# A change to a kernel

A Trainium2 kernel in raw Bass. Each change is traced through the code before it is run; then its result is given, and at the end why.

## The inputs

From the reference program:

~~~python
D_MODEL = 1024
BATCH = 1
SEQ = 1024
DEPTH = 1
DEC_BATCH = 1
DEC_SEQ = 512
PAST_LEN = 128
MIX_WIDTH = D_MODEL
HEAD_DIM = 64
D_FOURIER = MIX_WIDTH // 2
D_LRU = MIX_WIDTH - D_FOURIER
N_FOURIER_HEADS = D_FOURIER // HEAD_DIM
N_LRU_HEADS = D_LRU // HEAD_DIM
D_IN = D_FOURIER + 2 * D_LRU
CONV_WIDTH = 4
CONV_PAD_LEFT = 2
CONV_PAD_RIGHT = CONV_WIDTH - 1 - CONV_PAD_LEFT
LRU_C = 8.0
D_FF = 4 * D_MODEL
N_MOD = 6
EPS = 1e-6
kernel_name = "hybrid_fnet_rglru_adaln_encoder"
_drawn_inputs = setup_inputs
def setup_inputs(seed: int = 0) -> dict:
    key = jax.random.key(seed)
    ks = jax.random.split(key, 24)
    f32 = jnp.float32
    nrm = lambda k, shape, scale: (jax.random.normal(k, shape, f32) * scale).astype(f32)
    a0 = jax.random.uniform(ks[18], (DEPTH, 2, D_LRU), f32, 0.9, 0.999)
    return {
        "x_prompt": nrm(ks[0], (BATCH, SEQ, D_MODEL), 1.0),
        "x_sample": nrm(ks[1], (DEC_BATCH, DEC_SEQ, D_MODEL), 1.0),
        "c_prompt": nrm(ks[2], (BATCH, D_MODEL), 1.0),
        "c_sample": nrm(ks[3], (DEC_BATCH, D_MODEL), 1.0),
        "g_mix": 1.0 + nrm(ks[4], (DEPTH, D_MODEL), 0.02),
        "g_mlp": 1.0 + nrm(ks[5], (DEPTH, D_MODEL), 0.02),
        "w_mod": nrm(ks[6], (DEPTH, D_MODEL, N_MOD * D_MODEL), 0.5 * D_MODEL ** -0.5),
        "b_mod": nrm(ks[7], (DEPTH, N_MOD * D_MODEL), 0.02),
        "w_in": nrm(ks[8], (DEPTH, D_MODEL, D_IN), D_MODEL ** -0.5),
        "w_fourier": nrm(ks[9], (DEPTH, N_FOURIER_HEADS, HEAD_DIM, HEAD_DIM), HEAD_DIM ** -0.5),
        "conv_w": nrm(ks[10], (DEPTH, CONV_WIDTH, D_LRU), 0.5),
        "conv_b": nrm(ks[11], (DEPTH, D_LRU), 0.02),
        "w_rgate": nrm(ks[12], (DEPTH, 2, N_LRU_HEADS, HEAD_DIM, HEAD_DIM), HEAD_DIM ** -0.5),
        "b_rgate": nrm(ks[13], (DEPTH, 2, N_LRU_HEADS, HEAD_DIM), 0.02),
        "w_igate": nrm(ks[14], (DEPTH, 2, N_LRU_HEADS, HEAD_DIM, HEAD_DIM), HEAD_DIM ** -0.5),
        "b_igate": nrm(ks[15], (DEPTH, 2, N_LRU_HEADS, HEAD_DIM), 0.02),
        "lru_lambda": jnp.log(a0) - jnp.log1p(-a0),
        "w_out": nrm(ks[16], (DEPTH, MIX_WIDTH, D_MODEL), MIX_WIDTH ** -0.5),
        "w_ff1": nrm(ks[17], (DEPTH, D_MODEL, D_FF), D_MODEL ** -0.5),
        "w_ff2": nrm(ks[19], (DEPTH, D_FF, D_MODEL), D_FF ** -0.5),
        "g_final": 1.0 + nrm(ks[20], (D_MODEL,), 0.02),
    }
def setup_inputs(seed=0):
    import zlib
    import numpy as np
    out = dict(_drawn_inputs(seed))
    spreads = {}
    factors = {'g_mix': 8.0,
     'g_mlp': 18.057,
     'conv_b': 3.863,
     'b_rgate': 23.038,
     'b_igate': 8.0,
     'g_final': 8.049}
    for name, (base, spread) in spreads.items():
        noise = np.random.default_rng([zlib.crc32(name.encode()), seed]).standard_normal(out[name].shape)
        drawn = base * np.exp(spread * noise) if base else spread * noise
        out[name] = __import__('jax').numpy.asarray(drawn.astype(out[name].dtype))
    for name, factor in factors.items():
        out[name] = (out[name] * factor).astype(out[name].dtype)
    return out
~~~

## The kernel

This version passes the check below. Parts that the changes do not touch are left out, as marked.

~~~python
from contextlib import ExitStack
import numpy as np
import concourse.bass as bass
from concourse import mybir
F32 = mybir.dt.float32
F32R = mybir.dt.float32r
ALU = mybir.AluOpType
ACT = mybir.ActivationFunctionType
AX = mybir.AxisListType
P = 128
CH = 512
SEQS = (1024, 512)
# ... lines 13 to 39 left out
P1, P5, P6, P2, P7, P3, P4 = range(7)
U2, C11, B11, C22, B22, C12, B12, T1, T3, T2, T4 = range(1, 12)
HI_ORDER = ((P1, P2, P3, P5, P6, P7, P4), (P1, P5, P6, P2, P3, P7, P4))
# ... lines 43 to 53 left out
SUM_AT = ({P5: 1, P6: 2, P7: 3, P4: 4}, {P5: 1, P6: 2, P4: 3, P7: 4})
# ... lines 55 to 80 left out
def build_encoder(nc, vec_d, xT_d, w_mod_d, w_mod1_d, w_in_d, w_gate_d, w_four_d, w_out_d, w_ff1_d, w_ff2_d,
# ... lines 82 to 352 left out
    w1_sum, w1_hi_done, w1_lo_done = sem("w1_sum"), sem("w1_hi_done"), sem("w1_lo_done")
# ... lines 354 to 423 left out
    def _(sp):
# ... lines 425 to 524 left out
        def load_w2(n):
            j, g = divmod(n, GF)
            for at, b in enumerate(W2_PARTS[j]):
                m = first_load(n) + at
                if m < RAWS:
                    sp.wait_ge(ff1_mm, 7 * (NJ - 1) + (P1, P7, P7, P3, P7, P6)[m] + 1)
# ... lines 531 to 539 left out
        def load_hin(n):
            j, g = divmod(n, GF)
            if n < 3:
                sp.wait_ge(ff1_mm, 7 * (NJ - 1) + (P5, P3, P6)[n] + 1)
# ... lines 544 to 627 left out
    def _(pe):
# ... lines 629 to 859 left out
        def ff1_product(q, i):
            o = 7 * q + i
            own = 2 * (q % 2)
            buf = {P1: own, P6: own, P7: own, P4: own, P5: 1, P2: 2 - own, P3: 3}[i] * 2 * CH
# ... lines 864 to 875 left out
            elif i == P3:
                after(pe, hid_step, NHID * (q - 1) + C12)
            else:
                pe.wait_ge(ff1_copy, 4 * q + {P6: 1, P7: 2, P4: 3}[i])
            _, c0, c1 = JOBS[q]
            parts = [part for part in range(2) if c0 <= CH * part < c1]
            for part in parts:
# ... lines 883 to 886 left out
                for kk in range(FT):
                    w = slice(kk * P, (kk + 1) * P)
                    m = three_more(out, w1_hi[o % 4][:, w], w1_lo[o % 4][:, w], v_hi[:, kk], v_lo[:, kk],
                                   i in (P1, P5, P2, P3) and kk == 0, kk == FT - 1)
# ... lines 891 to 972 left out
    def _(act):
# ... lines 974 to 1257 left out
        def token_hi(i, part):
            v, v_hi, _ = token_operand(i, part)
            if i in (P1, P2, P3):
                act.wait_ge(hhi_done, (2 * NN if part else NN + (2 if i == P3 else 1)) * KD)
# ... lines 1262 to 1264 left out
        def split_w1_hi(q, i):
            o = 7 * q + i
            if o < 4:
                act.wait_ge(out_mm, 2 * KD + 3)
            else:
                act.wait_ge(ff1_mm, o - 3)
            if i in (P1, P2, P4):
                b = {P1: A11, P2: A12, P4: A22}[i]
                act.wait_ge(ld_w1[b], 16 * (q + 1))
                src = w1_raw[b]
            else:
                act.wait_ge(w1_sum, 4 * q + {P5: 1, P6: 2, P7: 3, P3: 4}[i])
                src = w1_s2 if i == P6 else w1_s[o % 4]
            act.activation(w1_hi[o % 4][:], src[:], ACT.Copy).then_inc(w1_hi_done, 1)
# ... lines 1279 to 1296 left out
        for n in range(NN, 2 * NN):
# ... lines 1298 to 1303 left out
            for k in range(1, KD):
# ... lines 1305 to 1307 left out
                elif n == NN + 2 and k == 2:
                    token_hi(P3, 0)
                    split_w1_hi(0, P1)
                    token_hi(P5, 0)
                elif n == NN + 2 and k == 3:
                    token_hi(P6, 0)
                elif n == NN + 2 and k == 4:
                    token_hi(P7, 0)
                    split_w1_hi(0, P5)
                elif n == NN + 2 and k == 5:
                    split_w1_hi(0, P6)
                    split_w1_hi(0, P2)
                elif n == NN + 2 and k == 6:
                    token_hi(P4, 0)
                square(n, k)
        def split_w2_hi(n):
            m = first_load(n)
            if n < 2:
                act.wait_ge(ff1_mm, 7 * (NJ - 1) + (P1, P7)[n] + 1)
            else:
                act.wait_ge(ff2_mm, NU * (n - 1))
            if W2_ADDS[n // GF]:
                act.wait_ge(w2_sum, sums_before(n + 1))
            else:
                act.wait_ge(ld_w2[m % RAWS], loaded(m))
            m += 2 if n // GF == 1 else 0
            act.activation(w2_hi[n % 2][:], w2_raw[m % RAWS][:], ACT.Copy).then_inc(w2_hi_done, 1)
        def split_hin_hi(n):
            act.wait_ge(ld_hin[n % 3], 16 * (n // 3 + 1))
            if n < 2:
                act.wait_ge(ff1_mm, 7 * (NJ - 1) + (P6, P3)[n] + 1)
            elif n == 2:
                for j in range(7):
                    act.wait_ge(st_hid[j], 16 * NJ)
            else:
                act.wait_ge(ff2_mm, NU * (n - 2))
            act.activation(hin_hi[n % 3][:], hin[n % 3][:], ACT.Copy).then_inc(hin_hi_done, 1)
        def fin_square(h, e):
            d = FT * (1 - e // 4) + DD[e % 4]
            j = (3, 4, 5, 6)[2 * h + e // 4]
            act.wait_ge(ff2_evac, NU * j + (e - 3 if h and e > 3 else UNITS_OF[e % 4]))
            if e == 0:
                after(act, norm_mm, (2 * NN + h) * h)
            elif e > 2:
                act.wait_ge(fin_added, 7 * h + e - 2)
            elif h > 0:
                act.wait_ge(fin_added, 7)
            size = CH if h and e > 3 else HTOK
            act.activation((fin_acc if e == 0 else fin_sq[e % 2])[:, 0:size], x2[:, d, h * HTOK:h * HTOK + size],
                           ACT.Square).then_inc(fin_sqd, 1)
        def small_square(u, i):
            d = DD[2 * u] + i
            if u == 1 and i == 0:
                act.wait_ge(last_evac, 1)
            else:
                act.wait_ge(ff2_evac, NU * 6 + 5 + u)
            act.activation(fin_b[:, 2 * u + i], x2[:, d, HTOK + CH:T], ACT.Square).then_inc(small_sqd, 1)
        def fin_root(h):
            act.wait_ge(norm_mm, 2 * NN + h + 1)
            after(act, rstd_done, (2 * NN + h) * h)
            act.activation(sd_half[:], bank[6][:, 0:6], ACT.Sqrt, bias=eps[:], scale=1.0 / D).then_inc(sd_done, 1)
        ff1_out(0, P1, S_B11, T1)
        split_w1_hi(0, P7)
        root(2 * NN - 1)
        diagonals(2 * NN - 1)
        split_w1_hi(0, P3)
        ff1_out(0, P6, S_T3, T2)
        split_w1_hi(0, P4)
        modulate(2 * NN - 1, range(4))
        split_w1_hi(1, P1)
        ff1_out(0, P7, S_B22, T2)
        modulate(2 * NN - 1, range(4, KD))
        token_hi(P1, 1)
        split_w1_hi(1, P5)
        token_hi(P5, 1)
        split_w1_hi(1, P6)
        first_relu_square(S_B11, B11, 1)
        first_relu_square(S_T3, B12, 3)
        ff1_out(0, P4, S_B21, T4)
        for q in range(1, NJ):
            ff1_out(q, P1, S_B11, T1)
            if q == 1:
                token_hi(P6, 1)
                split_w1_hi(1, P2)
# ... lines 1392 to 1401 stand in the diff
                ff1_out(q, P7, S_B22, T2)
            if q + 1 < NJ:
                split_w1_hi(q + 1, P1)
            else:
                split_w2_hi(0)
                split_hin_hi(0)
            if q > 1:
                ff1_out(q, P7, S_B22, T2)
            if q + 1 < NJ:
                split_w1_hi(q + 1, P5)
                split_w1_hi(q + 1, P6)
            if q == REST:
                split_w1_hi(q + 1, P2)
            ff1_out(q, P4, S_B21, T4)
            if q + 1 < NJ and q != REST:
                split_w1_hi(q + 1, P2)
        for n in range(NSTEP):
            if n + 1 < NSTEP - 1:
                split_w2_hi(n + 1)
                split_hin_hi(n + 1)
            if n in (17, 21):
                for e in range(4):
                    fin_square((n - 17) // 4 // 2, 4 * ((n - 17) // 4) + e)
            elif n == 22:
                fin_root(0)
            elif n == 25:
                split_hin_hi(n + 2)
                for e in range(3):
                    fin_square(1, e)
                split_w2_hi(n + 2)
                fin_square(1, 3)
                for d in range(KD - NPOOL, KD):
                    act.wait_ge(fin_sqd, KD + 4)
                    act.activation(x2[:, d, HTOK:HTOK + CH], x2[:, d, HTOK:HTOK + CH], ACT.Identity,
                                   scale=vec[:, V_GFIN + d:V_GFIN + d + 1]).then_inc(scaled, 1)
                for d in range(KD - NSMALL, KD):
                    act.activation(x2[:, d, HTOK + CH:T], x2[:, d, HTOK + CH:T], ACT.Identity,
                                   scale=vec[:, V_GFIN + d:V_GFIN + d + 1]).then_inc(scaled, 1)
        for e in range(4, 8):
            fin_square(1, e)
        act.wait_ge(norm_mm, 2 * NN + 2)
        act.activation(fin_diag[:, 0:CH], bank[6][:], ACT.Sqrt, bias=eps[:], scale=1.0 / D).then_inc(sd_done, 1)
        act.wait_ge(big_r, 1)
        act.activation(bank[6][:], fin_r[:], ACT.Copy).then_inc(big_ps, 1)
        for u in range(2):
            for i in range(2):
                small_square(u, i)
        act.wait_ge(norm_mm, 2 * NN + 3)
        act.activation(sd_half[:, 0:2], bank[7][:, 0:2], ACT.Sqrt, bias=eps[:], scale=1.0 / D).then_inc(sd_done, 1)
        act.wait_ge(norm_bc, 2 * NN + 3)
        act.activation(fin_s[:], bank[3][:, 0:QC], ACT.Copy).then_inc(small_r, 1)
    @block.vector
    def _(dve):
        own = [0]
        def mark(ins):
            own[0] += 1
            ins.then_inc(dve_own, 1)
            return own[0]
        def chain(ins):
            own[0] += 1
            ins.then_inc(dve_own, 1)
            dve.wait_ge(dve_own, own[0])
        def add_square(n, k):
            after(dve, sq_added, adds_v(n) + k - 1)
            dve.wait_ge(sq_done, n * KD + k + 1)
            dve.tensor_tensor(n_acc[:], n_acc[:], n_sq[k % 2][:], ALU.add).then_inc(sq_added, 1)
        def rstd(n):
            dve.wait_ge(sd_done, n + 1)
            after(dve, rstd_done, n)
            dve.reciprocal(rc[:], sd[:]).then_inc(rc_done, 1)
        def amplitude(dst, g, scale):
            for s in range(2):
                m = dve.scalar_tensor_tensor(dst[:, :, s], mod[:, scale, :, s], 1.0, vec[:, g:g + KD], ALU.add,
                                             ALU.mult)
            m.then_inc(amp_set, 1)
        def mod_columns(r):
            dve.wait_ge(mod_tr, NQ + r)
            src = bank[NBK][:].rearrange("p (b i h s) -> p i h b s", b=4, i=2, h=2)
            bm = vec[:, V_BMOD + 2 * r * KD:V_BMOD + 2 * (r + 1) * KD].rearrange("p (i h b) -> p i h b", i=2, h=2)
            dst = mod[:, 2 * r:2 * r + 2, :, :].rearrange("p i (h b) s -> p i h b s", h=2)
# ... lines 1482 to 1774 left out
        def token_sum(step, part):
            v = {i: token_operand(i, part)[0] for i in range(7)}
            dve.wait_ge(hhi_done, (2 * NN - 1 + part) * KD)
            after(dve, op_sum, 4 * part + SUM_AT[part][(P5, P6, P7, P4)[step - 1]] - 1)
            if step == 1:
                dve.wait_ge(st_x[1 if part else 0], 16)
                m = dve.tensor_tensor(v[P5], v[P7], v[P1], ALU.subtract)
            elif step == 2:
                if part == 0:
                    dve.wait_ge(st_x[2], 16)
                m = dve.tensor_tensor(v[P6], v[P3], v[P5], ALU.subtract)
            elif step == 3:
                m = dve.tensor_tensor(v[P7], v[P3], v[P7], ALU.subtract)
# ... lines 1788 to 1791 left out
        def token_lo(i, part):
# ... lines 1793 to 1795 left out
            dve.wait_ge(op_sum, 4 * part + {P1: 1, P5: 2, P6: at[P4], P2: at[P4], P7: at[P7], P3: at[P7], P4: at[P4]}[i])
# ... lines 1797 to 1829 left out
        def hid_out(q, step):
# ... lines 1831 to 1847 left out
            elif step == C12:
                dve.wait_ge(ff1_mm, 7 * q + P3 + 1)
# ... lines 1850 to 1878 left out
        def w1_add(q, i):
            o = 7 * q + i
            dve.wait_ge(ff1_mm, o - 3)
            dve.wait_ge(w1_sum, 4 * q + (2 if i == P7 else 3))
            if i == P7:
# ... lines 1884 to 1951 left out
        token_lo(P7, 0)
        rstd(2 * NN - 1)
        token_lo(P3, 0)
# ... lines 1955 to 1972 left out
        token_lo(P7, 1)
        token_lo(P3, 1)
        token_lo(P4, 1)
        hid_out(0, T4)
        for q in range(1, NJ):
# ... lines 1978 to 1983 left out
            if q == REST:
                w1_add(q + 1, P7)
                w1_add(q + 1, P3)
# ... lines 1987 to 2037 left out
    def _(pool):
# ... lines 2039 to 2077 left out
        def w1_add(q, i):
# ... lines 2079 to 2098 left out
            elif i == P7:
# ... lines 2100 to 2112 left out
        def w2_split_lo(n):
            m = first_load(n) + (2 if n // GF == 1 else 0)
            if n < 2:
                pool.wait_ge(ff1_mm, 7 * (NJ - 1) + (P2, P3)[n] + 1)
# ... lines 2117 to 2120 left out
        for q in range(NJ):
# ... lines 2122 to 2127 left out
            if q != REST + 1:
                w1_add(q, P7)
                w1_add(q, P3)
            w1_split_lo(q, P7)
            w1_split_lo(q, P3)
# ... lines 2133 to 2193 left out
~~~

## The check

Each version is built for the chip and then run in the instruction-level simulator with its race detector on. The run must end, and the outputs must be finite and agree with the reference within bounds. A version can fail by a data race, a semaphore race, a deadlock, NaN or inf, wrong values, a read of memory that it has not written, or a refusal by the build. The simulator fills memory that was never written with NaN and refuses most reads of bytes that still belong to an earlier tile.

## Change 1, to the kernel above

~~~diff
--- before.py
+++ after.py
@@ -1392,10 +1392,13 @@
                 first_relu_square(S_B22, B22, 5)
                 token_hi(P2, 1)
                 token_hi(P3, 1)
+                split_w1_hi(1, P7)
+                split_w1_hi(1, P3)
                 token_hi(P7, 1)
                 token_hi(P4, 1)
-            split_w1_hi(q, P7)
-            split_w1_hi(q, P3)
+            else:
+                split_w1_hi(q, P7)
+                split_w1_hi(q, P3)
             ff1_out(q, P6, S_T3, T2)
             split_w1_hi(q, P4)
             if q == 1:
~~~

### Trace

1. The single hunk is in the ACT block, in the loop `for q in range(1, NJ)`, inside the `if q == 1` branch. `split_w1_hi(1, P7)` and `split_w1_hi(1, P3)` move ahead of `token_hi(P7, 1)` and `token_hi(P4, 1)`. For q > 1 both splits stay, now under `else`. Buffers: `w1_hi[o % 4]`, `w1_s[o % 4]`, the token operands of part 1. Semaphores: `ff1_mm`, `w1_sum`, `w1_hi_done`, and whatever `token_hi` waits for and increments at P7 and P4 (its tail is left out).

2. Pairing of the `else`. It sits at the indent of `if q == 1:`, directly after that branch's last line `token_hi(P4, 1)`. So q == 1 runs P7 and P3 once each, and q > 1 runs them once each. The number of `w1_hi_done` increments is unchanged, and their order is P1, P5, P6, P2, P7, P3, P4 as before.

3. ACT order at q = 1 before: P2 split, relu squares, token_hi P2, P3, P7, P4, split P7, split P3, ff1_out P6. After: token_hi P2, P3, split P7, split P3, token_hi P7, P4, ff1_out P6. The question is whether split P7 or P3 waits for something that needs token_hi(P7, 1) or token_hi(P4, 1).

4. Indices: P1=0, P5=1, P6=2, P2=3, P7=4, P3=5, P4=6. For q=1, P7 gives o=11 and waits `ff1_mm >= 8`; P3 gives o=12 and waits `ff1_mm >= 9`. `ff1_mm` counts products: product o finished means o+1. So 8 means product (1, P1), o=7; 9 means (1, P5), o=8.

5. Which token operands do those products need? The job list `JOBS` is left out, but `parts = [part for part in range(2) if c0 <= CH * part < c1]` selects parts per job, and token_hi of part 1 is issued around q=0 and q=1. The product for q=1 may use part 1. Product (1, P1) needs operand P1 of part 1; (1, P5) needs P5 of part 1. `token_hi(P1, 1)` and `token_hi(P5, 1)` are issued before the loop, ahead of `first_relu_square`. Neither needs P7 or P4.

6. Could `ff1_mm` 8 or 9 be held by an earlier product that needs part 1 of P7 or P4? Products 0 to 6 belong to q=0. If job 0 spanned part 1, product (0, P6) would need `token_hi(P6, 1)`, issued at q=1 after `ff1_out(1, P1, ...)`; and `ff1_out(0, P6, S_T3, T2)` comes earlier on ACT, so job 0 cannot span part 1. That closes the q=0 products by the printed order.

7. Product (1, P1) and (1, P5) also wait for PSUM buffers. `ff1_out(1, P1, S_B11, T1)` stands at the head of the q=1 trip, and consumes product 7; so product 7 is already complete when the moved split is reached. For product 8, the buffer of P5 is `1 * 2 * CH`; its waits are in left-out lines. Does it need an ACT step later than the moved place? The unchanged `split_w1_hi(1, P3)` waits for 9 ahead of `ff1_out(1, P6)`, and the only ACT work between old and new place is the two token splits, which serve P7 and P4 operands and write no bank of P5.

8. The `w1_sum` waits: P7 needs `4*1 + 3 = 7`, P3 needs 8. Pool runs `w1_add(q, P7)` and `w1_add(q, P3)` for q=1 unless `q == REST + 1`; otherwise DVE does them inside its q == REST trip. If REST were 0, DVE's loop from 1 would never issue them, so REST is at least 1 and q=1 sums come from Pool. DVE's form waits `ff1_mm >= o - 3`; Pool's body is left out. If Pool's waits are of that kind, 8 and 9, they are met by products 7 and 8.

9. Could those Pool sums wait for token work? Pool's trip follows its own order, and whether it also runs `token_lo` for part 1 is not printed. DVE runs `token_lo(P7, 1)` and `token_lo(P4, 1)` before its loop, which wait for token_hi on ACT. That delays DVE's `hid_out(0, T4)`. Does product 8 need DVE's hid_out(0, T4)? T4 is fed by `ff1_out(0, P4, ...)`. Product (1, P5) reuses bank pair 1, which at q=0 held P5 and, by `P2: 2 - own`, P2 at q=1 only holds pair 0. At q=0, P2 uses pair 2. Pair 1's q=0 contents, P5, are read ahead of T4. Product 8's exact wait is among left-out lines.

10. Buffer reuse and counted waits. `w1_hi[11 % 4] = w1_hi[3]` was last read by product 7; wait 8 covers it. `w1_hi[0]` was last read by product 8; wait 9 covers it. token_hi order P2, P3, P7, P4 matches `HI_ORDER[1]` still, so its count is unaffected.

11. Nothing printed gives a cycle. The riskiest access is split P3 writing `w1_hi[0]`, closed by `act.wait_ge(ff1_mm, o - 3)`. The residual risk is a deadlock through product 8's or Pool's left-out waits. The forecast is a pass.

Verdict before the run: it passes the check (chance of passing: 77 in 100).

### Result

The version passed the check. It also gave the right result on a Trainium2 chip.

## Why change 1 passed

A near version failed with a data race:

~~~text
RaceCondition: Single-core race (core 0)
READ(w1_s3_221) without proper synchronization with prior op WRITE(w1_lo3_217) which is Pool instruction #72, but this READ is only synchronized with Pool instructions through #71.
Prior Instruction I-13133 :  PL TensorTensor wait:S[w1_hi_done]>=12 out=[dt.float32r@w1_lo3_217_set:[[512, 128], [1, 512]]] in=[dt.float32@w1_s3_221_set:[[512, 128], [1, 512]], dt.float32r@w1_hi3_213_set:[[512, 128], [1, 512]]] op=AluOpType.subtract  update:S[w1_lo_done]++1
[cut]
~~~

From that version to this one:

~~~diff
--- before.py
+++ after.py
@@ -1397,6 +1397,7 @@
                 token_hi(P7, 1)
                 token_hi(P4, 1)
-            split_w1_hi(q, P7)
-            split_w1_hi(q, P3)
+            else:
+                split_w1_hi(q, P7)
+                split_w1_hi(q, P3)
             ff1_out(q, P6, S_T3, T2)
             split_w1_hi(q, P4)
~~~

The riskiest point is the `else:`. At q = 1 the splits of P7 and P3 now stand before `token_hi(P7, 1)`, so the pair at the old place must not run again. With the `else:`, each runs once per trip, and `w1_hi_done` reaches o + 1 after product o's split: 12 for (1, P7), since o = 7 + 4 = 11.

The near version lacks that line, so both splits run twice at q = 1. Its message shows a Pool subtract that waits `S[w1_hi_done]>=12`, reads `w1_s3_221` and `w1_hi3_213`, and writes `w1_lo3_217`. Slot 3 is 11 % 4. The first P7 split releases that subtract. The second one's own waits, `ff1_mm` at 8 and `w1_sum` at 7, are already met, and neither covers the subtract, so nothing printed makes it wait for that subtract before it reads `w1_s3` and rewrites `w1_hi3`. The message sets a read of `w1_s3` against that subtract's write of `w1_lo3`, so the two names evidently share bytes. The reader's own instruction is cut off, but this second split fits: Pool's printed order puts `w1_split_lo(q, P7)` directly after `w1_add(q, P3)`, whose count of 8 the first P3 split has already waited for, and the message finds the reader synchronized through #71 but not with #72. Two extra increments would also put later `w1_hi_done` counts two ahead.

The rule comes from the code and the message: a counted semaphore and a ring of four slots need exactly one split per product. The earlier place itself is safe because `act.wait_ge(ff1_mm, o - 3)` still guards slot reuse, with 8 for slot 3 and 9 for slot 0.

The trace in hindsight. Step 2 decided it: each split runs once, with count and order of `w1_hi_done` unchanged. Step 10 closed slot reuse, with the right values 8 and 9.



Step 8 on Pool's `w1_add` waits, and steps 7 and 9 on product 8's waits, rested on left-out lines. Step 9's statement that pair 1's first contents are read ahead of T4 was a guess. The simulator pass settles the doubt about a deadlock through those lines for this version, and the separate chip run gave the right result.

To carry over. When a counted producer step is moved into one branch of a loop, check that the old place is skipped on that trip, so that the semaphore count and slot writes stay one per item; then recheck its slot-reuse wait at the new place.
